# A change to a kernel

A Trainium2 kernel in raw Bass. Each change is traced through the code before it is run; then its result is given, and at the end why.

## The inputs

From the reference program:

~~~python
D_MODEL = 1024
BATCH = 1
SEQ = 256
DEPTH = 2
CHUNK = 64
N_A_LAYERS = DEPTH // 2
N_B_LAYERS = DEPTH - N_A_LAYERS
EPS = 1e-6
MA_HEADS = 8
MA_QK = 64
MA_V = D_MODEL // MA_HEADS
MA_CONV = 4
MA_QK_COLS = 2 * MA_HEADS * MA_QK
MA_PROJ = MA_QK_COLS + 2 * D_MODEL + 2 * MA_HEADS
SB_HEADS = 16
SB_DIM = D_MODEL // SB_HEADS
SB_BLOCK = 128
PEER_HEADS = 8
PEER_NKEYS = 128
PEER_EXPERTS = PEER_NKEYS * PEER_NKEYS
PEER_QDIM = 256
PEER_TOPK = 16
PEER_BLOCK = 128
N_EVEN = (DEPTH + 1) // 2
N_ODD = DEPTH // 2
DIFF_HEADS = 4
DIFF_QK_DIM = 64
DIFF_V_DIM = 2 * DIFF_QK_DIM
ATTN_Q_BLOCK = 128
MOBA_HEADS = 4
MOBA_HEAD_DIM = 128
MOBA_BLOCK = 256
MOBA_TOPK = 3
MOBA_Q_CHUNK = 64
DIFF_QK_W = DIFF_HEADS * 2 * DIFF_QK_DIM
DIFF_V_W = DIFF_HEADS * DIFF_V_DIM
MOBA_W = MOBA_HEADS * MOBA_HEAD_DIM
HY_IN_W = 2 * DIFF_QK_W + DIFF_V_W + 3 * MOBA_W
HY_MIX_W = DIFF_V_W + MOBA_W
GLA_HEADS = 4
GLA_K_W = D_MODEL // 2
GLA_V_W = D_MODEL
GLA_DK = GLA_K_W // GLA_HEADS
LN_EPS = 1e-5
def setup_inputs(seed=0):
    out = dict(first_inputs(seed))
    for name, value in second_inputs(seed + 1).items():
        if name != "x":
            out[name + "_2"] = value
    return out
def setup_inputs(seed=0):
    import zlib
    import numpy as np
    out = dict(_drawn_inputs(seed))
    spreads = {}
    factors = {'ada_b': 3.009,
     'norm_mix_g': 5.918,
     'norm_ffn_g': 4.028,
     'ma_hnorm_g': 7.322,
     'kv_ada_b': 8.0,
     'kv_norm_g': 7.892,
     'k_norm_g': 8.0,
     'sb_q_norm_g': 8.0,
     'diff_lambda_2': 2.998,
     'diff_subln_2': 30.19,
     'gla_b_gate_2': 8.0,
     'gla_norm_2': 26.594}
    for name, (base, spread) in spreads.items():
        noise = np.random.default_rng([zlib.crc32(name.encode()), seed]).standard_normal(out[name].shape)
        drawn = base * np.exp(spread * noise) if base else spread * noise
        out[name] = jnp.asarray(drawn.astype(out[name].dtype))
    for name, factor in factors.items():
        out[name] = (out[name] * factor).astype(out[name].dtype)
    return out
~~~

## The kernel

This version passes the check below. Parts that the changes do not touch are left out, as marked.

~~~python
import numpy as np
import concourse.bass as bass
from concourse import mybir
from concourse.alu_op_type import AluOpType as ALU
from contextlib import ExitStack
D = 1024
T = 256
TB = T // 128
RING = 4
SPLITS = 3
EPS = 1e-6
LN_EPS = 1e-5
# ... lines 13 to 15 left out
GLA_LEVELS = 8
TILES = [("ada_a", 24), ("mlstm", 24), ("ada_b", 16), ("mlstm_out", 8), ("ada_c", 8), ("peer0q", 16), ("ada_d", 40), ("peer0", 256),
         ("ada_e", 8), ("sb", 16), ("ada_f", 8), ("sb_q", 8), ("sb_out", 8), ("peer1q", 16), ("ada_g", 8), ("peer1", 256),
         ("hy", 32), ("mlp0", 64), ("gla", 32), ("mlp1", 64)]
FIRST = {}
SPLIT_BEFORE, SPLIT_AT, SPLIT_TILES = {}, {}, []
N_TILES = 0
for _name, _n in TILES:
    FIRST[_name] = N_TILES
# ... lines 25 to 32 left out
def build(nc, io, out):
# ... lines 34 to 40 left out
    with ctx:
        def sem(name):
            return ctx.enter_context(nc.semaphore(name))
        def sbuf(name, shape, dtype=fp32):
            return ctx.enter_context(nc.sbuf_tensor(name, shape, dtype))
# ... lines 46 to 50 left out
        wsplit = sbuf("weight_split", [128, SPLITS, 2, D], fp32r)
# ... lines 52 to 66 left out
        class Place:
            def __init__(self, start=COMMON, end=ROUTE + 768):
                self.at, self.end = start, end
            def __call__(self, *shape, parts=128):
                n = int(np.prod(shape))
# ... lines 72 to 74 left out
                if len(shape) == 2:
                    v = v.rearrange("p (a b) -> p a b", b=shape[1])
                elif len(shape) == 3:
                    v = v.rearrange("p (a b c) -> p a b c", b=shape[1], c=shape[2])
                elif len(shape) == 4:
                    v = v.rearrange("p (a b c d) -> p a b c d", b=shape[1], c=shape[2], d=shape[3])
# ... lines 81 to 89 left out
        after_dve = Chain(dve, "dve_step_done")
# ... lines 91 to 113 left out
        split_ready = sem("weight_split_ready")
# ... lines 115 to 128 left out
        def split_w(t):
            return wsplit[:, SPLIT_AT[t] % SPLITS]
        def high_act(t):
            act.wait_ge(tile_full[t % RING], 16 * (t // RING + 1))
            if SPLIT_AT[t] >= SPLITS:
                act.wait_ge(tiles_used, SPLIT_TILES[SPLIT_AT[t] - SPLITS] + 1)
            act.activation(split_w(t)[:, HIGH, :], ring[:, t % RING, :], ACT.Copy).then_inc(high_ready, 1)
        def highs_act(t0, n):
            for t in range(t0, t0 + n):
                high_act(t)
        def rests_pool(t0, n):
            for t in range(t0, t0 + n):
                pool.wait_ge(high_ready, SPLIT_AT[t] + 1)
                w = split_w(t)
                pool.tensor_tensor(w[:, REST, :], ring[:, t % RING, :], w[:, HIGH, :].bitcast(fp32), ALU.subtract).then_inc(split_ready, 1)
        def lin_rows(t0, bank):
            for c in range(8):
                t = t0 + c
                pe.wait_ge(split_ready, SPLIT_AT[t] + 1)
# ... lines 148 to 153 left out
        def lin_cols(t, dst):
            pe.wait_ge(split_ready, SPLIT_AT[t] + 1)
# ... lines 156 to 163 left out
        def gate_w_dve(n, src):
            dve.wait_ge(gate_w_high, n + 1)
            dve.tensor_tensor(gate_w(REST), src, gate_w(HIGH).bitcast(fp32), ALU.subtract).then_inc(gate_w_ready, 1)
# ... lines 167 to 188 left out
        def turn_rest_dve(n):
            for g in range(4):
# ... lines 191 to 193 left out
                dve.tensor_tensor(part(REST), ps[:, 4 + g, :].rearrange("p (q t) -> p q t", q=4), part(HIGH).bitcast(fp32),
                                  ALU.subtract).then_inc(x_split_ready, 1)
# ... lines 196 to 213 left out
        def rms_dve(k, k_sq, arrived, count, scale, gain):
            dve.wait_ge(squares_ready, 2 * (k + 1))
            dve.tensor_scalar(var, ss, 1.0 / D, EPS, ALU.mult, ALU.add).then_inc(var_ready, 1)
            dve.wait_ge(arrived, count)
            scale_dve(scale, gain)
            dve.wait_ge(std_ready, k_sq + 1)
            after_dve(dve.reciprocal(rstd, std))
        def scale_dve(scale, gain):
            after_dve(dve.scalar_tensor_tensor(out=scale, in0=scale, scalar=1.0, in1=gain, op0=ALU.add, op1=ALU.mult))
        def modulate_dve(dst, shift, scale):
            for tb in range(TB):
                after_dve(dve.scalar_tensor_tensor(out=dst[:, tb], in0=x[:, tb], scalar=rstd[:, tb:tb + 1], in1=scale,
                                                   op0=ALU.mult, op1=ALU.mult))
                dve.tensor_tensor(dst[:, tb], dst[:, tb], shift, ALU.add).then_inc(src_ready, 1)
        def gated_residual_dve(k, gate, tmp, done_tiles):
            dve.wait_ge(tiles_used, done_tiles)
            dve.wait_ge(gate_in, 16 * (k + 1))
            for tb in range(TB):
                y = ps[:, 2 * tb:2 * tb + 2, :].rearrange("p a b -> p (a b)")
                after_dve(dve.tensor_tensor(tmp[:, tb], y, gate, ALU.mult))
                dve.tensor_tensor(x[:, tb], x[:, tb], tmp[:, tb], ALU.add).then_inc(x_ready if tb else x_half, 1)
# ... lines 235 to 238 left out
        def layer_norm_dve(k, done_tiles, g, b):
# ... lines 240 to 243 left out
            for tb in range(TB):
                y = ps[:, 2 * tb:2 * tb + 2, :].rearrange("p a b -> p (a b)")
                after_dve(dve.scalar_tensor_tensor(out=x[:, tb], in0=x[:, tb], scalar=ALPHA, in1=y, op0=ALU.mult, op1=ALU.add))
                after_dve(dve.bn_stats(bn[:, tb, 0, :], x[:, tb, 0:512]), dve.bn_stats(bn[:, tb, 1, :], x[:, tb, 512:1024]))
                after_dve(dve.bn_aggr(agg[:, tb], bn[:, tb].rearrange("p a b -> p (a b)")))
                dve.tensor_scalar(var[:, tb:tb + 1], agg[:, tb, 1:2], LN_EPS, None, ALU.add).then_inc(ln_var, 1)
                after_dve(dve.scalar_tensor_tensor(out=x[:, tb], in0=x[:, tb], scalar=agg[:, tb, 0:1], in1=g, op0=ALU.subtract, op1=ALU.mult))
                dve.wait_ge(ln_std, 2 * k + tb + 1)
                after_dve(dve.reciprocal(rstd[:, tb:tb + 1], std[:, tb:tb + 1]))
                dve.scalar_tensor_tensor(out=x[:, tb], in0=x[:, tb], scalar=rstd[:, tb:tb + 1], in1=b,
                                         op0=ALU.mult, op1=ALU.add).then_inc(x_ready if tb else x_half, 1)
# ... lines 255 to 262 left out
        def ada_row_pe(t0, bank, i=0):
            for c in range(8):
                ada_tile(t0 + c, c, bank, i)
        def ada_row_act(row, t0, bank, i=0):
            act.wait_ge(tiles_used, i * 16 + (t0 + 8))
# ... lines 268 to 293 left out
        def ada_pool(first_row, n_rows):
            with pool.Fori(0, n_rows) as i:
                pool.wait_ge(mod_row_ready, i + (first_row + 1))
                pool.dma_start(mods[bass.ds(i + first_row, 1), :], mod_row, accum_op=ALU.add).then_inc(mod_stored, 16)
# ... lines 298 to 312 left out
        def split_wait(before, p, i):
            pe.wait_ge(split_ready, i * (2 * PAIRS) + (before + p + 1))
        def dense_pe(t0, n, before, jbefore):
            def up(j, p, i, wait):
                split_wait(before, p, i)
                if wait:
                    pe.wait_ge(activated_ready, i * PAIRS + (jbefore + j - 2))
                w = wsplit[:, (before + p) % SPLITS]
# ... lines 321 to 324 left out
            def down(j, p, i, start, stop):
                split_wait(before, p, i)
                pe.wait_ge(hidden_ready, i * PAIRS + (jbefore + j + 1))
                w = wsplit[:, (before + p) % SPLITS]
# ... lines 329 to 344 left out
        def dense_act(t0, n, before, jbefore, func):
            def high(p, i):
                t = t0 + p
                act.wait_ge(tile_full[t % RING], i * (16 * 2 * PAIRS // RING) + 16 * (t // RING + 1))
                act.wait_ge(tiles_used, i * (2 * PAIRS) + (t0 + p - SPLITS + 1))
                act.activation(wsplit[:, (before + p) % SPLITS, HIGH, :], ring[:, t % RING, :], ACT.Copy).then_inc(high_ready, 1)
            def activate(j, p, i, wait):
                act.wait_ge(tiles_used, i * (2 * PAIRS) + (t0 + p + 1))
# ... lines 353 to 359 stand in the diff
            high(4, 0)
            for k in range(PAIRS):
                activate(k + 2, 2 * k + 2, 0, k >= 1)
                high(2 * k + 5, 0)
                high(2 * k + 6, 0)
            with act.Fori(1, (n - 2) // PAIRS - 1) as i:
                for k in range(PAIRS):
                    activate(k + 2, 2 * k + 2, i, True)
# ... lines 368 to 374 left out
        def dense_dve(t0, n, before, jbefore, factor):
            def rest(p, i):
                t = t0 + p
                dve.wait_ge(high_ready, i * (2 * PAIRS) + (before + p + 1))
                w = wsplit[:, (before + p) % SPLITS]
                dve.tensor_tensor(w[:, REST, :], ring[:, t % RING, :], w[:, HIGH, :].bitcast(fp32), ALU.subtract).then_inc(split_ready, 1)
# ... lines 381 to 384 left out
            def hidden_top(j, p, i, wait):
                dve.wait_ge(product_ready, i * PAIRS + (jbefore + j + 1))
                if wait:
                    dve.wait_ge(tiles_used, i * (2 * PAIRS) + (t0 + p + 1))
                dve.tensor_copy(hidden[:, j % 3, HIGH, :], activated[:, j % 3, :]).then_inc(hidden_high, 1)
            def hidden_rest(j, i):
                dve.wait_ge(hidden_high, i * PAIRS + (jbefore + j + 1))
                dve.tensor_tensor(hidden[:, j % 3, REST, :], activated[:, j % 3, :], hidden[:, j % 3, HIGH, :].bitcast(fp32),
                                  ALU.subtract).then_inc(hidden_ready, 1)
            def step(j, p1, p2, i, wait, ps_=None):
                product(j, i)
                if p1 is not None:
                    rest(p1, i)
                hidden_top(j, 2 * j - 3, i, wait)
# ... lines 399 to 406 stand in the diff
                step(k + 2, 2 * k + 5, 2 * k + 6, 0, k >= 1)
            with dve.Fori(1, (n - 2) // PAIRS - 1) as i:
                for k in range(PAIRS):
                    step(k + 2, 2 * k + 5, 2 * k + 6, i, True)
            for k in range(n - 2 - PAIRS, n - 2):
                p1, p2 = 2 * k + 5, 2 * k + 6
                step(k + 2, p1 if p1 < 2 * n else None, p2 if p2 < 2 * n else None, 0, True)
        routing = arena[:, 0:ROUTE].rearrange("p (t j) -> p t j", j=128)
# ... lines 415 to 431 left out
        ml_sc, ml_arg_r, ml_e_r, ml_p_r, ml_pv, ml_rd_r, ml_hh_r = (sem("mlstm_" + s) for s in (
            "scores_done", "decay_arg_ready", "decay_ready", "p_ready", "pv_done", "rden_ready", "hh_ready"))
# ... lines 434 to 497 left out
        def mlstm_act():
# ... lines 499 to 504 left out
            highs_act(ML_T, 3)
            act.wait_ge(ml_fabs, 1)
            act.activation(ml_lnf, ml_lnf, ACT.Exp, scale=-1.0).then_inc(ml_exp, 1)
# ... lines 508 to 510 left out
            act.activation(ml_nm, ml_sum, ACT.Exp, scale=-1.0).then_inc(ml_nm_ready, 1)
# ... lines 512 to 515 left out
            highs_act(ML_T + 11, 8)
# ... lines 517 to 520 left out
            highs_act(ML_T + 19, 5)
# ... lines 522 to 528 left out
            def decay(h):
# ... lines 530 to 532 left out
                act.activation(ml_e[:, h % 2, 0:T], ml_arg[:, h % 2, 0:T], ACT.Exp, scale=-1.0, bias=ml_cols[:, 0, 0, h:h + 1])
                act.activation(ml_e[:, h % 2, T:384], ml_arg[:, h % 2, T:384], ACT.Exp, scale=-1.0,
                               bias=ml_cols[:, 0, 1, h:h + 1]).then_inc(ml_e_r, 1)
            def heads_out(h):
                act.wait_ge(ml_rd_r, h + 1)
                for tb in range(TB):
                    act.activation(ml_hh[:, tb, h, :], ps[:, 2 + h % 2, 129 * tb:129 * tb + 128], ACT.Copy,
                                   scale=ml_rd[:, h, tb:tb + 1]).then_inc(ml_hh_r, 1)
# ... lines 541 to 546 left out
            highs_act(FIRST["mlstm_out"], 3)
            std_act(1, 16, ml_stat[:, 1], ml_stat[:, 2])
            turn_act(1)
            highs_act(FIRST["mlstm_out"] + 3, 5)
        def mlstm_dve():
# ... lines 552 to 559 left out
            after_dve(dve.tensor_scalar(ml_i, ps[0:8, 6, 0:T], ml_bif[:, 0:1], None, ALU.add))
            after_dve(dve.tensor_scalar(ml_f, ps[0:8, 7, 0:T], ml_bif[:, 1:2], None, ALU.add))
            dve.scalar_tensor_tensor(out=ml_lnf, in0=ml_f, scalar=-1.0, in1=ml_f, op0=ALU.mult, op1=ALU.max).then_inc(ml_fabs, 1)
            dve.wait_ge(ml_ln, 1)
            after_dve(dve.scalar_tensor_tensor(out=ml_f, in0=ml_f, scalar=0.0, in1=ml_lnf, op0=ALU.min, op1=ALU.subtract))
            after_dve(dve.tensor_tensor_scan(ml_F, ml_one, ml_f, 0.0, ALU.mult, ALU.add))
            after_dve(dve.tensor_tensor(ml_u, ml_i, ml_F, ALU.subtract))
            after_dve(dve.tensor_tensor_scan(ml_M, ml_zero, ml_u, 0.0, ALU.add, ALU.max))
            dve.tensor_tensor(ml_sum, ml_F, ml_M, ALU.add).then_inc(ml_msum, 1)
            for c in range(8):
# ... lines 570 to 574 left out
                for tap in range(1, 4):
                    last = dve.scalar_tensor_tensor(out=y[:, tap:T], in0=raw[:, 0:T - tap], scalar=ml_conv_w[:, c, 3 - tap:4 - tap],
                                                    in1=y[:, tap:T], op0=ALU.mult, op1=ALU.add)
                    if tap < 3:
                        after_dve(last)
                last.then_inc(ml_conv, 1)
            def arg(h):
                dve.wait_ge(ml_sc, h + 1)
                dve.tensor_tensor(ml_arg[:, h % 2], ps[:, 6 + h % 2, 0:384], ml_mask, ALU.add).then_inc(ml_arg_r, 1)
# ... lines 584 to 606 left out
            for tb in range(TB):
                after_dve(dve.tensor_tensor(ml_sq[:, tb], ml_hh[:, tb], ml_hh[:, tb], ALU.mult))
                after_dve(dve.tensor_reduce(ml_stat[:, 0, 8 * tb:8 * tb + 8], ml_sq[:, tb], AX.X, ALU.add))
            dve.tensor_scalar(ml_stat[:, 1], ml_stat[:, 0], 1.0 / 128, EPS, ALU.mult, ALU.add).then_inc(var_ready, 1)
# ... lines 611 to 617 left out
            for tb in range(TB):
                r = ml_stat[:, 3, 8 * tb:8 * tb + 8].unsqueeze(2).broadcast_to([128, 8, 128])
# ... lines 620 to 625 left out
        pr_val, pr_idxf = pr(TB, 16, 16), pr(TB, 16, 16)
        pr_idx = pr(TB, 16, 16).bitcast(u32)
        pr_cand, pr_c2 = pr(TB, 8, 256), pr(TB, 256)
        pr_g, pr_e = pr(TB, 8, 16), pr(TB, 8, 16)
        pr_pos, pr_half = pr(TB, 8, 16).bitcast(u32), pr(2, TB * 128).bitcast(u32)
# ... lines 631 to 651 left out
        def onehots_pool(l):
            pool.wait_ge(pr_cols_out, 2 * (l + 1))
            def turn(i, first):
# ... lines 655 to 658 left out
                for a in range(1, 8, 2):
                    onehots_free(pool, l, a, i, first)
                    pool.tensor_tensor(stat[:, 112 + a:113 + a], iota[:, 0:1], iota[:, 0:1], ALU.add)
                    for k in range(2):
                        at = 2 * a + k
                        last = pool.tensor_scalar(pr_ohj[:, a % 4, k, :], iota[:], pr_turn_j[:, at:at + 1], None, ALU.is_equal)
                    last.then_inc(pr_onehots_j, 1)
# ... lines 666 to 671 left out
        def peer_pe(l, turn, tq, t0):
# ... lines 673 to 699 left out
            for n, src in enumerate((pr_sel[:, 0], pr_sel[:, 1], pr_g.rearrange("p a h k -> p a (h k)"))):
# ... lines 701 to 721 left out
            dense_pe(t0, 128, SPLIT_BEFORE[f"peer{l}"], 128 * l)
        def peer_act(l, turn, k_sq, tq, t0):
            rms_act(2 * l + 1, k_sq, tok)
            highs_act(tq, 2)
# ... lines 726 to 737 left out
                    act.wait_ge(pr_scored, 16 * l + s - 1)
                act.activation(pr_q[:, s % 2, :], ps[:, 4 + s % 2, 0:T], ACT.Copy).then_inc(pr_q_out, 1)
                if s < 13:
                    high_act(tq + s + 3)
                if s:
                    scores_out(s - 1)
            scores_out(15)
            if l == 0:
# ... lines 746 to 751 stand in the diff
            act.activation(pr_cols[:, 0:2, :], ps[:, 6, :].rearrange("p (n t) -> p n t", n=2), ACT.Copy).then_inc(pr_cols_out, 1)
            act.activation(pr_cols[:, 2, :], ps[:, 7, 0:T], ACT.Copy).then_inc(pr_cols_out, 1)
            with act.Fori(0, 16) as i:
                for a in range(4):
                    act.wait_ge(pr_built, i * 8 + (128 * l + 2 * a + 2))
                    act.activation(routing[:, bass.ds(i * 16 + 4 * a, 4), :], ps[:, 4 + a, :].rearrange("p (k j) -> p k j", k=4),
                                   ACT.Copy).then_inc(pr_routed, 1)
            dense_act(t0, 128, SPLIT_BEFORE[f"peer{l}"], 128 * l, ACT.Gelu)
        def peer_dve(l, k_sq, t0):
            rms_dve(2 * l + 1, k_sq, rows_in, 16 * (12 if l else 6), rows[:, SCALE], rows[:, GAIN])
            modulate_dve(tok, rows[:, SHIFT], rows[:, SCALE])
            turn_rest_dve(8 if l else 2)
            dve.wait_ge(pr_par, 32 * (l + 1))
            def both(f):
                after_dve(*[f(tb) for tb in range(TB)])
            def top16(src, spare, val, idx):
                both(lambda tb: dve.max(val(tb)[:, 0:8], src(tb)))
                both(lambda tb: dve.max_index(idx(tb)[:, 0:8], val(tb)[:, 0:8], src(tb)))
# ... lines 770 to 787 stand in the diff
            flat = pr_pos.rearrange("p a h k -> p (a h k)")
            after_dve(dve.tensor_scalar(pr_half[:, 0], flat, 4, None, ALU.logical_shift_right))
            after_dve(dve.tensor_scalar(pr_half[:, 1], flat, 15, None, ALU.bitwise_and))
            after_dve(dve.tensor_copy(pr_halff, pr_half.rearrange("p n (a c) -> p n a c", a=2)))
            for n in range(2):
                for tb in range(TB):
                    after_dve(dve.tensor_tensor(pr_eq, pr_halff[:, n, tb].unsqueeze(2).broadcast_to([128, 128, 16]),
                                                pr_iota16.unsqueeze(1).broadcast_to([128, 128, 16]), ALU.is_equal))
                    eq4 = pr_eq.rearrange("p (h k) a -> p h k a", h=8)
                    idx = pr_idxf[:, tb].rearrange("p (h a) k -> p h a k", a=2)[:, :, n, :]
                    after_dve(dve.tensor_tensor(eq4, eq4, idx.unsqueeze(2).broadcast_to([128, 8, 16, 16]), ALU.mult))
                    after_dve(dve.tensor_reduce(pr_sel[:, n, tb], pr_eq, AX.X, ALU.add))
            dve.wait_ge(pr_exp, l + 1)
            after_dve(dve.tensor_reduce(pr_sum[:, 0], e, AX.X, ALU.add))
            after_dve(dve.reciprocal(pr_sum[:, 1], pr_sum[:, 0]))
            dve.tensor_tensor(g, e, pr_sum[:, 1].unsqueeze(2).broadcast_to([128, 16, 16]), ALU.mult).then_inc(pr_chosen, 1)
            dve.wait_ge(pr_cols_out, 2 * (l + 1))
            dve.wait_ge(mod_stored, 16 * (14 if l else 11))
            def onehots(i, first):
                for a in range(8):
                    onehots_free(dve, l, a, i, first)
                    for k in range(2):
                        at = 2 * a + k
                        last = dve.tensor_scalar(pr_ohi[:, a % 4, k, :], iota[:], chosen(0, at, 1, i, first), chosen(2, at, 1, i, first),
                                                 ALU.is_equal, ALU.mult)
                    if a % 2 == 0:
                        last = dve.tensor_tensor(pr_ohj[:, a % 4], iota[:].unsqueeze(1).broadcast_to([128, 2, 128]),
                                                 chosen(1, 2 * a, 2, i, first).unsqueeze(2).broadcast_to([128, 2, 128]), ALU.is_equal)
                    last.then_inc(pr_onehots, 1)
# ... lines 817 to 824 left out
            dense_dve(t0, 128, SPLIT_BEFORE[f"peer{l}"], 128 * l, weights)
            gated_residual_dve(2 * l + 1, edge_b, tok, t0 + 256)
# ... lines 827 to 836 left out
        (sb_par, sb_rows_in, sb_ev, sb_z, sb_az, sb_exp, sb_l, sb_lm_r, sb_cum, sb_ca_r, sb_a_r, sb_pv, sb_o_r) = (sem("sb_" + s) for s in (
            "params_in", "kv_rows_in", "kvq_out", "z_done", "abs_ready", "exp_ready", "ln_ready", "log1m_ready", "cumsum_done",
            "log_a_ready", "a_ready", "pv_done", "o_out"))
# ... lines 840 to 910 left out
        def sb_act():
            rms_act(2, 3, tok)
            highs_act(SB_T, 2)
            ada_row_act(11, FIRST["ada_e"], 4)
            turn_act(3)
            highs_act(SB_T + 2, 9)
# ... lines 917 to 921 left out
            highs_act(SB_T + 11, 5)
            out_of_psum(sb_v, 4, SB_T + 16)
            turn_act(4)
            highs_act(FIRST["sb_q"], 2)
            ada_row_act(12, FIRST["ada_f"], 0)
            highs_act(FIRST["sb_q"] + 2, 6)
# ... lines 928 to 931 left out
            def softplus(heads):
                for h in heads:
# ... lines 934 to 936 left out
                    act.activation(sb_abs[:, h % 2], ps[:, h % 2, 0:384], ACT.Abs).then_inc(sb_az, 1)
                for h in heads:
                    act.wait_ge(sb_az, h + 1)
                    act.activation(sb_abs[:, h % 2], sb_abs[:, h % 2], ACT.Exp, scale=-1.0).then_inc(sb_exp, 1)
# ... lines 941 to 943 left out
            def part(h):
# ... lines 945 to 947 left out
                act.activation(sb_a[:, h % 2], sb_ca[:, h % 2], ACT.Exp).then_inc(sb_a_r, 1)
# ... lines 949 to 955 left out
            highs_act(FIRST["sb_out"], 3)
# ... lines 957 to 960 left out
            highs_act(FIRST["sb_out"] + 3, 5)
        def sb_dve():
# ... lines 963 to 970 left out
            for n, (src, seen) in enumerate(((sb_k, 0), (sb_q, 4))):
                for tb in range(TB):
                    dve.wait_ge(sb_ev, seen + tb + 1)
                    after_dve(dve.tensor_tensor(sb_sq[:, tb], src[:, tb], src[:, tb], ALU.mult))
                    after_dve(dve.tensor_reduce(sb_stat[:, 0, 32 * n + 16 * tb:32 * n + 16 * tb + 16],
                                                sb_sq[:, tb].rearrange("p (h v) -> p h v", h=16), AX.X, ALU.add))
                if n == 0:
                    turn_rest_dve(4)
            dve.tensor_scalar(sb_stat[:, 1], sb_stat[:, 0], 1.0 / 64, EPS, ALU.mult, ALU.add).then_inc(var_ready, 1)
            dve.wait_ge(std_ready, 5)
            after_dve(dve.reciprocal(sb_stat[:, 3], sb_stat[:, 2]))
            for n, (src, gain) in enumerate(((sb_k, sb_kg), (sb_q, sb_qg))):
                for tb in range(TB):
                    v = src[:, tb].rearrange("p (h v) -> p h v", h=16)
                    r = sb_stat[:, 3, 32 * n + 16 * tb:32 * n + 16 * tb + 16].unsqueeze(2).broadcast_to([128, 16, 64])
                    after_dve(dve.tensor_tensor(v, v, r, ALU.mult))
                    dve.tensor_tensor(v, v, gain.unsqueeze(1).broadcast_to([128, 16, 64]), ALU.mult).then_inc(src_ready, 1)
            def log1m(h):
                dve.wait_ge(sb_l, h + 1)
                after_dve(dve.scalar_tensor_tensor(out=sb_sp[:, h % 2], in0=ps[:, h % 2, 0:384], scalar=0.0, in1=sb_abs[:, h % 2],
                                                   op0=ALU.max, op1=ALU.add))
# ... lines 992 to 994 left out
            def log_part(h):
# ... lines 996 to 998 left out
                dve.scalar_tensor_tensor(out=sb_ca[:, h % 2], in0=ps[:, 2 + h % 2, 0:384], scalar=0.0, in1=sb_bias,
                                         op0=ALU.min, op1=ALU.add).then_inc(sb_ca_r, 1)
# ... lines 1001 to 1019 left out
        (hy_par, hy_ev, hy_lam_in, hy_lam_r, hy_sc, hy_nm_r, hy_p_r, hy_w_r, hy_t_d, hy_t_r, hy_pv, hy_o_r, hy_r_r) = (sem("hy_" + s) for s in (
            "params_in", "proj_out", "lambda_in", "lambda_exp", "scores_done", "neg_max_ready", "p_ready", "w_ready", "w_turned",
            "w_turned_out", "pv_done", "o_ready", "rsum_ready"))
# ... lines 1023 to 1086 left out
        def hy_act():
            highs_act(HY_T, 2)
            turn_act(9)
            highs_act(HY_T + 2, 1)
            for n in range(3):
                highs_act(HY_T + 8 * n + 3, 8 if n < 2 else 5)
# ... lines 1093 to 1099 left out
            act.activation(hy_l2[:, 2:4], hy_l2[:, 0:2], ACT.Exp).then_inc(hy_lam_r, 1)
            def soft(u):
                kind, h, n = UNITS[u]
                scale = 64 ** -0.5 if kind == "d" else 128 ** -0.5
                for m in range(n):
# ... lines 1105 to 1110 left out
                    for tb in range(TB):
                        lo, hi = (0, 128) if tb == 0 else (128, 384)
                        act.activation(hy_p[:, b, lo:hi], hy_s[:, b, lo:hi], ACT.Exp, scale=scale, bias=hy_nm[:, b, 2 + tb:3 + tb],
# ... lines 1114 to 1119 left out
            def outs(u):
# ... lines 1121 to 1124 left out
                for tb in range(TB):
                    scale = 1.0 if kind == "d" else hy_r[:, 2 * (u % 2), tb:tb + 1]
                    act.activation(hy_o[:, tb, at:at + 128], ps[:, 6 + u % 2, tb * 128:(tb + 1) * 128], ACT.Copy,
                                   scale=scale).then_inc(hy_o_r, 1)
            soft(0)
            for u in range(8):
                if u:
                    turned_w(u - 1)
                    outs(u - 1)
                if u < 7:
                    soft(u + 1)
            turned_w(7)
            outs(7)
            std_act(6, 8, hy_stat[:, 1], hy_stat[:, 2])
# ... lines 1139 to 1144 stand in the diff
            dve.wait_ge(hy_par, 16 * 7)
            l4 = hy_lam.rearrange("p (a b) n -> p a b n", b=2)
            after_dve(dve.tensor_tensor(hy_lp, l4[:, :, 0, :], l4[:, :, 1, :], ALU.mult))
            dve.tensor_reduce(hy_l2[:, 0:2], hy_lp, AX.X, ALU.add).then_inc(hy_lam_in, 1)
            after_dve(dve.tensor_scalar(hy_subln, hy_subln, 1.0 - LAMBDA_INIT, None, ALU.mult))
            def rope(src, dst, cos, sin, n, half):
                v = src.rearrange("p (n a f) -> p n a f", n=n, a=2)
                o = dst.rearrange("p (n a f) -> p n a f", n=n, a=2)
                xc = hy_t[:, 0].rearrange("p (n a f) -> p n a f", n=n, a=2)
                xs = hy_t[:, 1].rearrange("p (n a f) -> p n a f", n=n, a=2)
                c4 = cos.unsqueeze(1).unsqueeze(1).broadcast_to([128, n, 2, half])
                s4 = sin.unsqueeze(1).unsqueeze(1).broadcast_to([128, n, 2, half])
                after_dve(dve.tensor_tensor(xc, v, c4, ALU.mult), dve.tensor_tensor(xs, v, s4, ALU.mult))
                after_dve(dve.tensor_tensor(o[:, :, 0], xc[:, :, 0], xs[:, :, 1], ALU.subtract))
                return dve.tensor_tensor(o[:, :, 1], xc[:, :, 1], xs[:, :, 0], ALU.add)
            dve.wait_ge(hy_ev, 2)
            for tb in range(TB):
                last = rope(hy_h[:, tb, 0:1024], hy_ropd[:, tb], hy_cd[:, tb], hy_sd[:, tb], 16, 32)
                last.then_inc(src_ready, 1)
                dve.wait_ge(src_ready, src_count(10) + tb + 1)
            dve.wait_ge(hy_ev, 6)
            for tb in range(TB):
                last = rope(hy_h[:, tb, 1536:2560], hy_ropm[:, tb], hy_cm[:, tb], hy_sm[:, tb], 8, 64)
                last.then_inc(src_ready, 1)
                dve.wait_ge(src_ready, src_count(11) + tb + 1)
            dve.wait_ge(hy_lam_r, 1)
            after_dve(dve.tensor_tensor(hy_l2[:, 4:5], hy_l2[:, 3:4], hy_l2[:, 2:3], ALU.subtract))
            after_dve(dve.tensor_scalar(hy_l2[:, 5:6], hy_l2[:, 4:5], -LAMBDA_INIT, None, ALU.add))
            neg_lam = hy_l2[:, 5:6]
            def maxima(u):
                kind, h, n = UNITS[u]
                scale = 64 ** -0.5 if kind == "d" else 128 ** -0.5
                for m in range(n):
# ... lines 1178 to 1181 left out
                    after_dve(dve.tensor_tensor(hy_s[:, b], ps[:, b, 0:384], hy_mask, ALU.add))
                    after_dve(dve.reduce_max(hy_nm[:, b, 0:1], hy_s[:, b, 0:128], AX.X), dve.reduce_max(hy_nm[:, b, 1:2], hy_s[:, b, 128:384], AX.X))
                    dve.tensor_scalar(hy_nm[:, b, 2:4], hy_nm[:, b, 0:2], -scale, None, ALU.mult).then_inc(hy_nm_r, 1)
            def weigh(u):
# ... lines 1186 to 1197 left out
                for tb in range(TB):
                    lo, hi = (0, 128) if tb == 0 else (128, 384)
                    after_dve(dve.tensor_scalar(hy_u[:, u % 2, lo:hi], hy_p[:, b + 1, lo:hi], hy_r[:, b + 1, tb:tb + 1], None, ALU.mult))
                    after_dve(dve.scalar_tensor_tensor(out=hy_w[:, u % 2, lo:hi], in0=hy_p[:, b, lo:hi], scalar=hy_r[:, b, tb:tb + 1],
                                                       in1=hy_u[:, u % 2, lo:hi], op0=ALU.mult, op1=ALU.add))
# ... lines 1203 to 1210 left out
            for tb in range(TB):
                o = hy_o[:, tb, 0:512]
                after_dve(dve.tensor_tensor(hy_sq[:, tb], o, o, ALU.mult))
                after_dve(dve.tensor_reduce(hy_stat[:, 0, 4 * tb:4 * tb + 4], hy_sq[:, tb].rearrange("p (h v) -> p h v", h=4), AX.X, ALU.add))
            dve.tensor_scalar(hy_stat[:, 1], hy_stat[:, 0], 1.0 / 128, 1e-5, ALU.mult, ALU.add).then_inc(var_ready, 1)
            dve.wait_ge(std_ready, 7)
            after_dve(dve.reciprocal(hy_stat[:, 3], hy_stat[:, 2]))
            for tb in range(TB):
                o = hy_o[:, tb, 0:512].rearrange("p (h v) -> p h v", h=4)
                after_dve(dve.tensor_tensor(o, o, hy_stat[:, 3, 4 * tb:4 * tb + 4].unsqueeze(2).broadcast_to([128, 4, 128]), ALU.mult))
                dve.tensor_tensor(o, o, hy_subln.unsqueeze(1).broadcast_to([128, 4, 128]), ALU.mult).then_inc(src_ready, 1)
# ... lines 1222 to 1242 left out
        gl_low = gl(T, parts=16)
        gl_q, gl_k, gl_b, gl_one = gl(4, T), gl(4, T), gl(4, T), gl(T)
        gl_g, gl_l = gl(2, T), gl(2, T)
        gl_d = gl(2, 4, T)
        gl_qd, gl_kd = gl(GLA_LEVELS, 4 * T), gl(GLA_LEVELS, 4 * T)
        gl_v, gl_r = gl(TB, D), gl(TB, D)
        gl_m = gl_d.rearrange("p a h t -> p (a h) t")
        gl_ln_rows = gl_qd[:, 0:2]
# ... lines 1251 to 1261 stand in the diff
            for dst, src in ((gl_wl, io["gla_low"]), (gl_wu, io["gla_up"]), (gl_bg, io["gla_bg"]), (gl_mask, io["gla_mask"]),
                             (gl_norm, io["gla_norm"].partition_broadcast(128))):
                pool.dma_start(dst, src).then_inc(gl_par, 16)
        def gla_pe():
            turn_pe(14, x)
            turned_split(14)
            pe.wait_ge(gl_par, 16 * 5)
            pe.wait_ge(gate_w_ready, 2)
            for c in range(8):
                mm = passes(ps[0:16, 6, 0:T], lambda part: gate_w(part)[:, c, :], lambda part: hTsplit[:, part, c, :], c == 0, c == 7)
            mm.then_inc(gl_low_d, 1)
            for c in range(8):
                if c >= 2:
                    pe.wait_ge(gl_qk, c - 1)
                lin_cols(GL_T + c, ps[:, 4 + c % 2, 0:T])
                if c < 4:
                    pe.wait_ge(gl_low_r, 1)
                    if c >= 1:
                        pe.wait_ge(gl_abs, c)
                    pe.matmul(ps[:, 7, 0:T], gl_wu[:, c * 128:(c + 1) * 128], gl_low, start=True, stop=True).then_inc(gl_gd, 1)
            lin_rows(GL_T + 8, 0)
            pe.wait_ge(gl_qk, 8)
            pe.wait_ge(gl_abs, 4)
            lin_rows(GL_T + 16, 4)
            pe.wait_ge(gl_vr, 4)
            def head(lvl, src, h, lo):
                return src[:, lvl, h * T + lo:h * T + lo + 128]
            def scores(h):
                if h >= 1:
                    pe.wait_ge(gl_p_r, h)
                    pe.wait_ge(gl_off, h)
                for lvl in range(GLA_LEVELS):
                    for b in range(2):
                        at = 256 * (lvl % 2) + 128 * b
                        if lvl < GLA_LEVELS - 1:
                            k, q = head(lvl + 1, gl_kd, h, 128 * b), head(lvl + 1, gl_qd, h, 128 * b)
                        else:
                            k, q = gl_k[:, h, 128 * b:128 * b + 128], gl_q[:, h, 128 * b:128 * b + 128]
                        pe.matmul(ps[:, lvl // 2, at:at + 128], k, q, start=True, stop=True)
                pe.matmul(ps[:, 4, 0:128], head(0, gl_kd, h, 0), head(0, gl_qd, h, 128), start=True, stop=True).then_inc(gl_att, 1)
            def values(h):
                pe.wait_ge(gl_p_r, h + 1)
                pe.wait_ge(gl_off, h + 1)
# ... lines 1305 to 1310 left out
            pe.wait_ge(gl_qk_r, GLA_LEVELS)
# ... lines 1312 to 1319 left out
        def gla_act():
            act.wait_ge(gl_par, 16 * 5)
            gate_w_act(gl_wl)
            highs_act(GL_T, 2)
            turn_act(14)
            high_act(GL_T + 2)
            act.wait_ge(gl_low_d, 1)
            act.activation(gl_low, ps[0:16, 6, 0:T], ACT.Copy).then_inc(gl_low_r, 1)
            for c in range(8):
                act.wait_ge(tiles_used, GL_T + c + 1)
                dst = gl_q[:, c, :] if c < 4 else gl_k[:, c - 4, :]
                act.activation(dst, ps[:, 4 + c % 2, 0:T], ACT.Copy, scale=128 ** -0.5 if c < 4 else 1.0).then_inc(gl_qk, 1)
                high_act(GL_T + c + 3)
                if c < 4:
                    act.wait_ge(gl_abs, c + 1)
                    act.activation(gl_l[:, c % 2], gl_l[:, c % 2], ACT.Exp, scale=-1.0).then_inc(gl_exp, 1)
                    act.wait_ge(gl_exp, c + 1)
                    act.activation(gl_l[:, c % 2], gl_l[:, c % 2], ACT.Ln, bias=1.0).then_inc(gl_ln, 1)
# ... lines 1338 to 1346 stand in the diff
                act.activation(gl_v[:, tb], ps[:, 2 * tb:2 * tb + 2, :].rearrange("p a b -> p (a b)"), ACT.Copy).then_inc(gl_vr, 1)
            highs_act(GL_T + 19, 5)
            act.wait_ge(tiles_used, GL_T + 24)
            for tb in range(TB):
                act.activation(gl_r[:, tb], ps[:, 4 + 2 * tb:6 + 2 * tb, :].rearrange("p a b -> p (a b)"), ACT.Silu).then_inc(gl_vr, 1)
            def off(h):
                act.wait_ge(gl_att, h + 1)
                if h >= 2:
                    act.wait_ge(gl_pv, h - 1)
                act.activation(gl_po[:, h % 2], ps[:, 4, 0:128], ACT.Copy).then_inc(gl_off, 1)
            def outs(h):
                act.wait_ge(gl_pv, h + 1)
                for tb in range(TB):
                    act.activation(gl_o[:, tb, 256 * h:256 * h + 256], ps[:, 6 + h % 2, 256 * tb:256 * tb + 256], ACT.Copy).then_inc(gl_o_r, 1)
            off(0)
            for h in range(4):
                if h < 3:
                    off(h + 1)
                outs(h)
            highs_act(GL_T + 24, 3)
# ... lines 1367 to 1372 stand in the diff
            dve.wait_ge(gl_one_set, 1)
            gate_w_dve(1, gl_wl)
            turn_rest_dve(14)
            def logits(h):
                dve.wait_ge(gl_gd, h + 1)
                after_dve(dve.tensor_scalar(gl_g[:, h % 2], ps[:, 7, 0:T], gl_bg[:, h:h + 1], None, ALU.add))
                dve.scalar_tensor_tensor(out=gl_l[:, h % 2], in0=gl_g[:, h % 2], scalar=-1.0, in1=gl_g[:, h % 2], op0=ALU.mult, op1=ALU.max).then_inc(gl_abs, 1)
            def running(h):
                dve.wait_ge(gl_ln, h + 1)
                g = gl_g[:, h % 2]
                after_dve(dve.scalar_tensor_tensor(out=g, in0=g, scalar=0.0, in1=gl_l[:, h % 2], op0=ALU.min, op1=ALU.subtract))
                after_dve(dve.tensor_scalar(g, g, 1.0 / 16, None, ALU.mult))
                after_dve(dve.tensor_tensor_scan(gl_b[:, h, :], gl_one, g, 0.0, ALU.mult, ALU.add))
            for h in range(4):
# ... lines 1387 to 1405 stand in the diff
                if lvl < GLA_LEVELS - 1:
                    differences(lvl + 1)
                decayed(lvl)
            for h in range(4):
                dve.wait_ge(gl_att, h + 1)
                if h >= 2:
                    dve.wait_ge(gl_pv, h - 1)
                mask = gl_mask.unsqueeze(2).broadcast_to([128, GLA_LEVELS, 2, 128])
                a4 = ps[:, 0:4, :].rearrange("p n (l b t) -> p (n l) b t", l=2, b=2)
                after_dve(dve.tensor_tensor(gl_m.rearrange("p l (b t) -> p l b t", b=2), a4, mask, ALU.mult))
                dve.tensor_reduce(gl_pd[:, h % 2], gl_m.rearrange("p l t -> p t l"), AX.X, ALU.add).then_inc(gl_p_r, 1)
                dve.wait_ge(gl_p_r, h + 1)
            dve.wait_ge(gl_o_r, 8)
            sq = gl_m.rearrange("p l t -> p (l t)").rearrange("p (a n) -> p a n", a=2)
            for tb in range(TB):
                after_dve(dve.tensor_tensor(sq[:, tb], gl_o[:, tb], gl_o[:, tb], ALU.mult))
                after_dve(dve.tensor_reduce(gl_stat[:, 0, 4 * tb:4 * tb + 4], sq[:, tb].rearrange("p (h v) -> p h v", h=4), AX.X, ALU.add))
            dve.tensor_scalar(gl_stat[:, 1], gl_stat[:, 0], 1.0 / 256, 1e-5, ALU.mult, ALU.add).then_inc(var_ready, 1)
            dve.wait_ge(gl_vr, 4)
            for tb in range(TB):
                r = gl_r[:, tb].rearrange("p (h v) -> p h v", h=4)
                after_dve(dve.tensor_tensor(r, r, gl_norm.unsqueeze(1).broadcast_to([128, 4, 256]), ALU.mult))
# ... lines 1428 to 1430 left out
            for tb in range(TB):
                o = gl_o[:, tb].rearrange("p (h v) -> p h v", h=4)
                dve.tensor_tensor(o, o, gl_stat[:, 3, 4 * tb:4 * tb + 4].unsqueeze(2).broadcast_to([128, 4, 256]), ALU.mult).then_inc(src_ready, 1)
# ... lines 1434 to 1437 left out
        def _(eng):
# ... lines 1439 to 1442 left out
            for name, n in TILES:
                t0 = FIRST[name]
                free, before = (split_ready, SPLIT_BEFORE[name]) if name in SPLIT_BEFORE else (tiles_used, t0)
                with eng.Fori(0, n // RING - (name == TILES[-1][0])) as i:
                    for s in range(RING):
                        eng.wait_ge(free, i * RING + (before + s + 1))
                        eng.dma_start(ring[:, s, :], io["stream"][bass.ds(i * RING + (t0 + RING + s), 1), :, :].rearrange("a p n -> p (a n)")).then_inc(tile_full[s], 16)
# ... lines 1450 to 1454 left out
        def _(eng):
# ... lines 1456 to 1462 left out
            ada_pool(2, 1)
            rests_pool(ML_T, 24)
            ada_pool(3, 2)
            load_gate(0, ml_gate)
            rests_pool(FIRST["mlstm_out"], 8)
            load_rows(1)
            peer_pool(0)
            rests_pool(FIRST["peer0q"], 2)
# ... lines 1471 to 1476 stand in the diff
            load_rows(2)
            sb_pool()
            load_gate(2, sb_gate)
            rests_pool(SB_T, 2)
            ada_pool(11, 1)
            rests_pool(SB_T + 2, 14)
            rests_pool(FIRST["sb_q"], 2)
            ada_pool(12, 1)
            rests_pool(FIRST["sb_q"] + 2, 6)
            rests_pool(FIRST["sb_out"], 8)
            load_rows(3)
# ... lines 1488 to 1504 stand in the diff
        def _(eng):
            eng.wait_ge(consts_in, 32)
            eng.wait_ge(silu_c_ready, 1)
            ada_row_pe(FIRST["ada_a"], 0)
            ada_row_pe(FIRST["ada_a"] + 8, 2)
            ada_row_pe(FIRST["ada_a"] + 16, 4)
            eng.wait_ge(mod_row_ready, 3)
            mlstm_pe()
            peer_pe(0, 2, FIRST["peer0q"], FIRST["peer0"])
            sb_pe()
            peer_pe(1, 8, FIRST["peer1q"], FIRST["peer1"])
# ... lines 1516 to 1520 left out
        def _(eng):
# ... lines 1522 to 1526 left out
            peer_act(0, 2, 2, FIRST["peer0q"], FIRST["peer0"])
            sb_act()
            peer_act(1, 8, 5, FIRST["peer1q"], FIRST["peer1"])
# ... lines 1530 to 1534 left out
        def _(eng):
# ... lines 1536 to 1538 left out
            peer_dve(0, 2, FIRST["peer0"])
            sb_dve()
            peer_dve(1, 5, FIRST["peer1"])
# ... lines 1542 to 1545 left out
def row_tiles(w):
    n = w.shape[1] // D
    return w.reshape(8, 128, n, D).transpose(2, 0, 1, 3).reshape(-1, 128, D)
def col_tiles(w):
    n = w.shape[1] // 128
    return w.reshape(8, 128, n, 128).transpose(2, 1, 0, 3).reshape(-1, 128, D)
def dense_tiles(up, down):
    n = up.shape[0]
# ... lines 1554 to 1562 left out
def constants():
# ... lines 1564 to 1566 left out
    c = {"ident": np.eye(128, dtype=f), "iota": np.broadcast_to(n.astype(f), (128, 128)).copy(), "ones": np.ones((128, 128), f)}
# ... lines 1568 to 1580 left out
    for lvl in range(1, GLA_LEVELS):
        m = 128 >> lvl
# ... lines 1583 to 1623 left out
def kernel(**inputs):
# ... lines 1625 to 1628 left out
    io = {k: nc.dram_tensor("in_" + k, v.shape, mybir.dt.float32, kind="ExternalInput").ap() for k, v in arrays.items()}
# ... lines 1630 to 1633 left out
~~~

## The check

Each version is built for the chip and then run in the instruction-level simulator with its race detector on. The run must end, and the outputs must be finite and agree with the reference within bounds. A version can fail by a data race, a semaphore race, a deadlock, NaN or inf, wrong values, a read of memory that it has not written, or a refusal by the build. The simulator fills memory that was never written with NaN and refuses most reads of bytes that still belong to an earlier tile.

## Change 1, to the kernel above

~~~diff
--- before.py
+++ after.py
@@ -353,7 +353,6 @@
                 if wait:
                     act.wait_ge(hidden_ready, i * PAIRS + (jbefore + j - 2))
                 act.activation(activated[:, j % 3, :], ps[:, 4 + j % 3, 0:T], func).then_inc(activated_ready, 1)
-            highs_act(t0, SPLITS)
             activate(0, 0, 0, False)
             high(3, 0)
             activate(1, 1, 0, False)
@@ -399,8 +398,6 @@
                 if p2 is not None:
                     rest(p2, i)
                 hidden_rest(j, i)
-            for p in range(3):
-                rest(p, 0)
             step(0, 3, None, 0, False)
             step(1, 4, None, 0, False)
             for k in range(PAIRS):
@@ -746,6 +743,7 @@
                 ada_d_act()
             else:
                 ada_row_act(13, FIRST["ada_g"], 0)
+            highs_act(t0, SPLITS)
             act.wait_ge(pr_exp_in, l + 1)
             act.activation(pr_e, pr_e, ACT.Exp).then_inc(pr_exp, 1)
             act.wait_ge(pr_cols_t, l + 1)
@@ -770,18 +768,20 @@
                 both(lambda tb: dve.match_replace(spare(tb), val(tb)[:, 0:8], src(tb), -3.0e38))
                 both(lambda tb: dve.max(val(tb)[:, 8:16], spare(tb)))
                 both(lambda tb: dve.max_index(idx(tb)[:, 8:16], val(tb)[:, 8:16], spare(tb)))
+            def head(h):
+                for tb in range(TB):
+                    v = pr_val[:, tb, 2 * h:2 * h + 2]
+                    last = dve.tensor_tensor(pr_cand[:, tb, h].rearrange("p (a b) -> p a b", a=16),
+                                             v[:, 0].unsqueeze(2).broadcast_to([128, 16, 16]), v[:, 1].unsqueeze(1).broadcast_to([128, 16, 16]), ALU.add)
+                after_dve(last)
+                top16(lambda tb: pr_cand[:, tb, h], lambda tb: pr_c2[:, tb], lambda tb: pr_g[:, tb, h], lambda tb: pr_pos[:, tb, h])
             for s in range(16):
                 dve.wait_ge(pr_s_out, 16 * l + s + 1)
                 top16(lambda tb: pr_s[:, s % 2, tb], lambda tb: pr_s2[:, tb], lambda tb: pr_val[:, tb, s], lambda tb: pr_idx[:, tb, s])
                 dve.memset(stat[:, 253:254], 0.0).then_inc(pr_topped, 1)
+                if s % 2:
+                    head(s // 2)
             after_dve(dve.tensor_copy(pr_idxf, pr_idx))
-            for tb in range(TB):
-                v = pr_val[:, tb].rearrange("p (h a) k -> p h a k", a=2)
-                after_dve(dve.tensor_tensor(pr_cand[:, tb].rearrange("p h (a b) -> p h a b", a=16),
-                                            v[:, :, 0, :].unsqueeze(3).broadcast_to([128, 8, 16, 16]),
-                                            v[:, :, 1, :].unsqueeze(2).broadcast_to([128, 8, 16, 16]), ALU.add))
-            for h in range(8):
-                top16(lambda tb: pr_cand[:, tb, h], lambda tb: pr_c2[:, tb], lambda tb: pr_g[:, tb, h], lambda tb: pr_pos[:, tb, h])
             g = pr_g.rearrange("p a h k -> p (a h) k")
             e = pr_e.rearrange("p a h k -> p (a h) k")
             dve.tensor_tensor(e, g, g[:, :, 0].unsqueeze(2).broadcast_to([128, 16, 16]), ALU.subtract).then_inc(pr_exp_in, 1)
@@ -1139,6 +1139,7 @@
             highs_act(HY_T + 24, 3)
             turn_act(12)
             highs_act(HY_T + 27, 5)
+            highs_act(FIRST["mlp0"], SPLITS)
             ln_act(0)
         def hy_dve():
             turn_rest_dve(9)
@@ -1251,11 +1252,14 @@
         gl_pd, gl_po = gl(2, T), gl(2, 128)
         gl_o = gl(TB, D)
         gl_stat = gl(4, TB * 4)
-        (gl_par, gl_one_set, gl_low_d, gl_low_r, gl_gd, gl_abs, gl_exp, gl_ln, gl_qk, gl_vr, gl_dec, gl_mag, gl_e, gl_qk_r, gl_att, gl_off, gl_p_r,
+        (gl_par, gl_one_set, gl_low_d, gl_low_r, gl_gd, gl_abs, gl_exp, gl_ln, gl_qk, gl_vr, gl_dec, gl_zeroed, gl_e, gl_qk_r, gl_att, gl_off, gl_p_r,
          gl_pv, gl_o_r) = (sem("gla_" + s) for s in (
              "params_in", "ones_set", "low_done", "low_out", "gate_done", "abs_ready", "exp_ready", "ln_ready", "qk_out", "v_r_out",
-             "b_diff_ready", "b_mag_ready", "decay_ready", "decayed_ready", "att_done", "off_out", "p_ready", "pv_done", "o_out"))
+             "b_diff_ready", "decayed_zeroed", "decay_ready", "decayed_ready", "att_done", "off_out", "p_ready", "pv_done", "o_out"))
         GL_T = FIRST["gla"]
+        def gla_zero_pool():
+            pool.memset(gl_qd, 0.0).then_inc(gl_zeroed, 1)
+            pool.memset(gl_kd, 0.0).then_inc(gl_zeroed, 1)
         def gla_pool():
             pool.wait_ge(x_ready, 6)
             pool.memset(gl_one, 1.0).then_inc(gl_one_set, 1)
@@ -1338,9 +1342,7 @@
             for lvl in range(GLA_LEVELS):
                 act.wait_ge(gl_dec, lvl + 1)
                 d = gl_d[:, lvl % 2]
-                act.activation(d, d, ACT.Abs).then_inc(gl_mag, 1)
-                act.wait_ge(gl_mag, lvl + 1)
-                act.activation(d, d, ACT.Exp, scale=-1.0).then_inc(gl_e, 1)
+                act.activation(d, d, ACT.Exp).then_inc(gl_e, 1)
                 high_act(GL_T + 11 + lvl)
             act.wait_ge(tiles_used, GL_T + 16)
             for tb in range(TB):
@@ -1367,6 +1369,7 @@
             std_act(7, 8, gl_stat[:, 1], gl_stat[:, 2])
             turn_act(15)
             highs_act(GL_T + 27, 5)
+            highs_act(FIRST["mlp1"], SPLITS)
             ln_act(2)
         def gla_dve():
             dve.wait_ge(gl_par, 16 * 5)
@@ -1387,19 +1390,24 @@
                 logits(h)
                 running(h)
             flat_b = gl_b.rearrange("p h t -> p (h t)")
+            def halves(lvl, v):
+                m = 128 >> lvl
+                b = v.rearrange("p (n e) -> p n e", e=2 * m)
+                return b[:, :, 0:m], b[:, :, m:2 * m]
             def differences(lvl):
+                b1, b2 = halves(lvl, flat_b)
+                d1, d2 = halves(lvl, gl_d[:, lvl % 2].rearrange("p h t -> p (h t)"))
                 m = 128 >> lvl
-                n = 4 * T // (2 * m)
-                b = flat_b.rearrange("p (n e) -> p n e", e=2 * m)
-                edge = b[:, :, m - 1:m].broadcast_to([128, n, 2 * m])
-                d = gl_d[:, lvl % 2].rearrange("p h t -> p (h t)").rearrange("p (n e) -> p n e", e=2 * m)
-                dve.tensor_tensor(d, b, edge, ALU.subtract).then_inc(gl_dec, 1)
+                edge = b1[:, :, m - 1:m].broadcast_to(list(b1.shape))
+                dve.tensor_tensor(d1, edge, b1, ALU.subtract)
+                dve.tensor_tensor(d2, b2, edge, ALU.subtract).then_inc(gl_dec, 1)
             def decayed(lvl):
                 dve.wait_ge(gl_e, lvl + 1)
-                d = gl_d[:, lvl % 2].rearrange("p h t -> p (h t)")
-                after_dve(dve.tensor_tensor(gl_qd[:, lvl], gl_q.rearrange("p h t -> p (h t)"), d, ALU.mult),
-                          dve.tensor_tensor(gl_kd[:, lvl], gl_k.rearrange("p h t -> p (h t)"), d, ALU.mult))
+                d1, d2 = halves(lvl, gl_d[:, lvl % 2].rearrange("p h t -> p (h t)"))
+                dve.tensor_tensor(halves(lvl, gl_kd[:, lvl])[0], halves(lvl, gl_k.rearrange("p h t -> p (h t)"))[0], d1, ALU.mult)
+                after_dve(dve.tensor_tensor(halves(lvl, gl_qd[:, lvl])[1], halves(lvl, gl_q.rearrange("p h t -> p (h t)"))[1], d2, ALU.mult))
                 dve.memset(stat[:, 249:250], 0.0).then_inc(gl_qk_r, 1)
+            dve.wait_ge(gl_zeroed, 2)
             dve.wait_ge(gl_qk, 8)
             differences(0)
             for lvl in range(GLA_LEVELS):
@@ -1471,6 +1479,7 @@
             ada_pool(5, 1)
             rests_pool(FIRST["peer0q"] + 2, 14)
             ada_pool(6, 5)
+            rests_pool(FIRST["peer0"], SPLITS)
             onehots_pool(0)
             peer_gate_pool(0)
             sb_rows_pool()
@@ -1488,17 +1497,21 @@
             peer_pool(1)
             rests_pool(FIRST["peer1q"], 16)
             ada_pool(13, 1)
+            rests_pool(FIRST["peer1"], SPLITS)
             onehots_pool(1)
             peer_gate_pool(1)
             ln_pool(0, rows)
             hy_pool()
             rests_pool(HY_T, 32)
+            rests_pool(FIRST["mlp0"], SPLITS)
             ln_pool(1, rows)
+            gla_zero_pool()
             gla_pool()
             rests_pool(GL_T, 24)
             eng.wait_ge(gl_att, 4)
             ln_pool(2, gl_ln_rows)
             rests_pool(GL_T + 24, 8)
+            rests_pool(FIRST["mlp1"], SPLITS)
             ln_pool(3, rows)
             eng.wait_ge(mod_stored, 16 * 14)
         @block.tensor
~~~

### Trace

1. Hunks in order.
- `dense_act` loses `highs_act(t0, SPLITS)`, and `dense_dve` loses `rest(0..2, 0)`. These touch wsplit slots, `high_ready` and `split_ready`.
- `peer_act` gains `highs_act(t0, SPLITS)` before the `pr_exp_in` wait.
- `peer_dve` forms each head's candidates inside the score loop (`pr_cand`, `pr_c2`, `pr_g`, `pr_pos`).
- `hy_act` and `gla_act` gain highs for mlp0 and mlp1 before `ln_act`.
- `gl_mag` becomes `gl_zeroed`, and Pool zeroes `gl_qd` and `gl_kd`.
- `gla_act` drops Abs and its wait, and Exp loses scale -1.
- `differences` and `decayed` work on halves, and DVE waits `gl_zeroed` 2.
- Pool gains `rests_pool(..., SPLITS)` before both `onehots_pool` calls, after the HY rests and after the last GLA rests, plus `gla_zero_pool()`.

2. Highs. All four dense calls lose three highs, and peer0, peer1, mlp0 and mlp1 each regain three. ACT order keeps tile order: peer0 after `ada_d_act`, peer1 after row 13, mlp0 after HY_T+31, mlp1 after GL_T+31. Each `high_act` waits `tile_full` and the use of the tile three splits back, so slot reuse is closed by `act.wait_ge(tiles_used, SPLIT_TILES[...] + 1)`. `high(3, 0)` still follows as count `before+4`.

3. Can the earlier highs block? For mlp0 they wait on the last HY tiles being used by PE, whose rests precede on Pool, and on ring slots freed by earlier splits. Neither needs `ln_act(0)`. For the peers, ACT reaches them without `pr_exp_in`, and Pool's rests follow `ada_pool(6, 5)` or `ada_pool(13, 1)`, whose mod rows ACT has already produced. No cycle shows.

4. Candidates. At s=1, `head(0)` reads `pr_val[:, tb, 0:2]`, shape [128,2,16]. Both rows were written by `top16` under `both`, which chains each stage. Outputs are [128,16,16] from two broadcasts. At s=15, `head(7)` reads rows 14 and 15. `after_dve(last)` names only tb=1, but the VectorE queue is strict FIFO, so tb=0 finished earlier. `pr_c2` is reused serially through the chain. The buffers have their own `pr(...)` allocations in the printed lines.

5. GLA values. `gl_b` sums non-positive terms, so it falls along t. In a first half b1 >= edge and in a second half b2 <= edge, so `edge - b1` and `b2 - edge` both equal minus the old absolute value. Plain Exp gives the old factor. Level 0: m=128, halves of 256 per head. Level 3: m=16. Level 7: m=1, shape [128,512,1]. The views are consistent.

6. Who writes the halves `decayed` omits? Pool zeroes all of `gl_qd` and `gl_kd`, and DVE waits `gl_zeroed` 2 before its first write there. Level 0's matmul reads kd at 0..127 and qd at 128..255, both written. Deeper levels read whole 128-blocks: the zero halves were formerly finite values, and the later multiply by `gl_mask` selects pairs. The lines building the mask are partly left out, but the causal half pairing (first-half k, second-half q) fits the zeros.

7. `gl_dec` is on d2 only. ACT reads both d1 and d2, and VectorE FIFO completion puts d1 before it. The next write of that `gl_d` slot follows `decayed`, whose `after_dve` wait on the second multiply covers both reads of the slot. `gl_kd`'s multiply has no increment, but the later chained multiply and the `gl_qk_r` memset follow it.

8. Early zeroing: can it hit live hybrid buffers? Pool has passed mlp0's `high_ready`, which ACT raises after `turn_act(12)`, the last turn out of `hy_o`. That turn follows the PE reads and DVE's final writes. mlp0's own buffers are not shown in this arena. Placement lines are left out; nothing printed contradicts it.

9. `split_ready` now has Pool for p=0..2 and DVE from p=3 inside one block. Is DVE's p=3 increment ordered after Pool's p=1 and p=2? Start with peers. Pool performs the three rests, then `onehots_pool`, whose `pr_onehots_j` feeds the one-hot build that must precede `dense_pe`. DVE's `rest(3)` needs `high(3)`, which needs tile t0 used by PE, after the routing build. So Pool's three increments lie behind it. Closed by the `last.then_inc(pr_onehots_j, 1)` chain.

10. Now mlp0, with B = `before`. Pool: `rests_pool(FIRST["mlp0"], SPLITS)` raises B+1, B+2, B+3; then comes `ln_pool(1, rows)`, needed only by the later norm. PE: tile 0 waits B+1, tile 1 waits B+2, tile 2 waits B+3. ACT: `activate(0, 0, 0, False)` waits `tiles_used` t0+1, then `high(3, 0)` waits t0+3-3+1 = t0+1. DVE: `step(0, 3, ...)` runs `rest(3)`, which waits `high_ready` B+4, then increments `split_ready`.

11. So `rest(3)` follows Pool's first rest only, through PE's tile 0. Search for another edge from Pool's second or third rest to DVE:
- `layer_norm_dve(0)` needs rows from `ln_pool(0)`, issued before those rests.
- `turn_rest_dve` takes PE and ACT products.
- Tile 3's ring slot was freed by an HY split.
- `high_ready` B+4 counts ACT only.
- `product` (partly left out) takes the activation, which hangs on tile 0.

No printed edge exists.

12. A permitted schedule: Pool finishes rest(0), giving B+1, and lags. PE uses tile 0, ACT does activate(0) and high(3), DVE does rest(3) and raises the count to B+2. PE's wait of B+2 for tile 1 is met by DVE's increment while tile 1's REST is unwritten. In the old code all these increments sat on DVE in order, so no such choice existed.

13. mlp1 repeats it: `rests_pool(FIRST["mlp1"], SPLITS)`, then `ln_pool(3, rows)`, with no Pool product consumed by PE or DVE between. In the usual timing Pool ends its three rests while the layer norm runs, so values would probably be right; the defect is in ordering alone.

14. A middle trip, i=1 in `Fori`: DVE increments alone, each behind `high`, which needs tile p-3 used. Single producer, closed. The switch back to Pool for GLA is behind `pool.wait_ge(x_ready, 6)` in `gla_pool`, which needs DVE's layer norm after mlp0.

15. Weighing: GLA algebra, zeroing and peer hoisting hold on the printed lines. The mlp handover of `split_ready` from Pool to DVE leaves B+2 and B+3 able to be met by increments of two unordered engines. A detector that judges ordering rather than observed timing would report that first at mlp0. The remaining doubt is whether left-out `dense_pe` or `layer_norm_dve` lines supply an edge. The forecast is a semaphore race.

Verdict before the run: it fails with a semaphore race (chance of passing: 36 in 100).

### Result

The version failed with a semaphore race.

~~~text
SemaphoreRace: DVE (I-13799) increments semaphore 127:weight_split_ready from 643 to 644 and is not ordered after SP (I-14705)'s wait for it >= 642, which can be met by Pool (I-1599) (incremented it to 642) and also by this update: on hardware the wait may pass after either.
~~~

## Trying a fix

Steps 10 to 13 found this. At mlp0, B is 640: Pool I-1599 is the rest giving 642, DVE I-13799 is `rest(3)`, giving 644. The reported waiter is SP's `eng.wait_ge(free, ...)` at `s` = 1. DVE needs all three Pool increments before its first.

~~~diff
--- before.py
+++ after.py
@@ -399,4 +399,5 @@
                     rest(p2, i)
                 hidden_rest(j, i)
+            dve.wait_ge(split_ready, before + SPLITS)
             step(0, 3, None, 0, False)
             step(1, 4, None, 0, False)
~~~

The wait for 643 puts every DVE increment of the block behind all three Pool increments, so no wait for 641 to 643 can count DVE's instead. `dense_dve` is shared, so mlp1 gets 739 likewise. Pool's rests need only ACT's highs and earlier tiles, none behind this wait, so a deadlock is unlikely. GLA's halves and its early zeroing, perhaps not yet reached by the failed run, are the remaining risk. Chance of passing: 85 in 100.

The patched version passed the check.

The patch cures the handover in the simulator; the patched version was not run on a chip. It keeps the whole change and gives up only DVE's freedom to start `step(0, 3, ...)` before Pool's third rest. For the peers, step 9 already had that order. mlp1, the other place, shares `dense_dve`. Naming SP's wait as the ring reload rests on that block's left-out header, so it is likely rather than shown. The candidate, GLA and zeroing hunks passed together; none was tested alone.

## Why change 1 failed

An increment that a wait did not count is safe if it is ordered after the wait, or after the increments that the wait counted. At mlp0 the increment of `rest(3)` on DVE was neither: of the block's three Pool rests it followed only the first.

If the named waiter is the stream loader, Pool's first rest plus DVE's increment can satisfy it while Pool still needs `ring[:, 1, :]`, so the DMA may overwrite that tile. PE's wait for tile 1 is exposed alike. A chip can be harmed: the Trainium skill's page "Trainium Architecture — The Big Picture" says that the engines run in parallel and synchronise only through semaphores. That schedule is not run.

Before the change, `rest(p, 0)` for p = 0 to 2 stood on DVE ahead of `rest(3)`, in the same queue.

The trace in hindsight. The forecast was right. Steps 10 to 12 decided it, and they hold. Step 12 follows PE's wait for tile 1; the message names an SP wait, likely the ring reload, which the trace did not examine. The result settles the doubt of step 15: the left-out lines supply no sufficient edge at mlp0. Step 13's same fault at mlp1 was not reported separately, and the wait added in `dense_dve` covers both. Steps 6 and 8 leaned on left-out mask and placement lines; the patched version keeps that code, as it keeps the candidates of step 4, and passes.

To carry over. When part of a run of increments on one semaphore moves to another engine, list every waiter, the buffer-reload queue included. For each wait, check that every increment, of either engine, that the wait does not count is ordered after the wait or after the increments that it counted. Making the first increment of the engine that takes over the count wait for the last of the engine before it, as DVE here waits for Pool's third rest, is one way to get this.
